# Two conditioned decoder layers: MLA with retention, cross-attention and feed-forward blocks

A Trainium2 kernel in Tile, and a series of changes to it. Each change is traced through the code, then its result is given.

The kernel works on 256 tokens as two 128-row tiles `xr[0]` and `xr[1]`, with most weight products formed from high and low F32R halves by three matmuls (`mm3`, or the same three written out). `unit` loads weights into a `raw` tile, ScalarE copies the high half into `wh`, VectorE subtracts to get `wl`, and TensorE accumulates in PSUM tiles of tag `acc`, `tr` or `at`. The modulation weights go through the same `raw` slots; three of their groups are queued in `ada_queue` and taken between projection units or after the last one. After the pools of `e1` close, `drive` runs one generator per token tile with the second `LAG` steps behind, so that both read one loaded unit. Tile orders all engines by the accesses to tiles and by the slots of each tag.

## The inputs

The reference program's inputs, by name, type and shape:

~~~text
x: float32 [1, 256, 1024]
c: float32 [1, 1024]
ctx: float32 [1, 256, 1024]
c_ctx: float32 [1024]
w_ada: float32 [1, 1024, 6144]
b_ada: float32 [1, 6144]
g_norm1: float32 [1, 1024]
w_in: float32 [1, 1024, 2592]
g_q: float32 [1, 256]
w_uq: float32 [1, 256, 768]
g_kv: float32 [1, 256]
w_ukv: float32 [1, 256, 1024]
ret_decay: float32 [1, 2, 4]
g_ret: float32 [1, 512]
w_out: float32 [1, 1024, 1024]
g_norm2: float32 [1, 1024]
w_up: float32 [1, 1024, 5632]
conv_w: float32 [1, 3, 5632]
conv_b: float32 [1, 5632]
w_down: float32 [1, 2816, 1024]
g_final: float32 [1024]
mem_2: float32 [1, 256, 1024]
w_in_2: float32 [1, 1024, 2816]
sinks_2: float32 [1, 8]
hgrn_lb_2: float32 [2, 512]
hgrn_onorm_2: float32 [1, 128]
w_out_2: float32 [1, 1024, 1024]
g_mix_pre_2: float32 [1, 1024]
g_mix_post_2: float32 [1, 1024]
g_mem_2: float32 [1, 1024]
g_x_pre_2: float32 [1, 1024]
g_x_post_2: float32 [1, 1024]
wq_x_2: float32 [1, 1024, 1024]
wk_x_2: float32 [1, 1024, 1024]
wv_x_2: float32 [1, 1024, 1024]
wo_x_2: float32 [1, 1024, 1024]
g_ffn_pre_2: float32 [1, 1024]
g_ffn_post_2: float32 [1, 1024]
w_gate_2: float32 [1, 1024, 2816]
w_up_2: float32 [1, 1024, 2816]
w_down_2: float32 [1, 2816, 1024]
~~~

## The kernel

This version passes the check below. Parts that the changes do not touch are left out, as marked.

~~~python
import math
from contextlib import ExitStack
import numpy as np
import concourse.bass as bass
import concourse.tile as tile
from concourse import mybir
F32 = mybir.dt.float32
F32R = mybir.dt.float32r
BF16 = mybir.dt.bfloat16
U32 = mybir.dt.uint32
AF = mybir.ActivationFunctionType
ALU = mybir.AluOpType
AX = mybir.AxisListType
PSUM = bass.MemoryType.PSUM
P = 128
T = 256
D = 1024
KD = D // P
FF = 2816
KF = FF // P
EPS = 1e-6
LAG = 6
FM_COLS = {}
# ... lines 24 to 29 left out
NFM = _o
ROW_COLS = {}
_o = 0
for _n, _w in (("g_ret", 512), ("onorm", 128), ("sinks", 8), ("ret_decay", 8), ("g_final", 1024),
               ("g_mix_post", 1024), ("g_x_post", 1024), ("g_ffn_post", 1024), ("b_ada", 6144)):
    ROW_COLS[_n] = (_o, _o + _w)
    _o += _w
NROW = _o
CST = {}
_o = 0
for _n, _w in (("ident", 128), ("mcos", 64), ("msin", 64), ("rcos", 128), ("rsin", 256), ("wexp", 4),
               ("rpos", 384), ("rneg", 384), ("ipos", 256)):
    CST[_n] = (_o, _o + _w)
    _o += _w
# ... lines 44 to 51 left out
def body(tc, A, out):
    nc = tc.nc
    es = ExitStack()
    with es:
        _body(nc, tc, A, out, es)
def _body(nc, tc, A, out, es):
    pool = lambda name, bufs=1, **kw: es.enter_context(tc.tile_pool(name=name, bufs=bufs, **kw))
    cp = pool("cp")
    ps = pool("ps", space=PSUM)
    sm = pool("sm", bufs=6)
    per = pool("per")
    def acc_tile():
        return ps.tile([P, 512], F32, tag="acc", name="acc", bufs=4)
    def tr_tile():
        return ps.tile([P, 512], F32, tag="tr", name="tr", bufs=2)
    def at_tile():
        return ps.tile([P, 512], F32, tag="at", name="at", bufs=2)
    def small(w=1, tag="sm", bufs=None):
        kw = {} if bufs is None else {"bufs": bufs}
        return sm.tile([P, w], F32, tag=f"{tag}{w}", name=f"{tag}{w}", **kw)
    fm = cp.tile([P, NFM], F32, name="fm")
    nc.sync.dma_start(fm, A["fm"])
    FM = lambda n, i=None: (fm[:, FM_COLS[n][0]:FM_COLS[n][1]] if i is None
                            else fm[:, FM_COLS[n][0] + i:FM_COLS[n][0] + i + 1])
    def bc_row(dst, name, a=0, b=None):
        o, e = ROW_COLS[name]
        e = e if b is None else o + b
        o = o + a
        nc.sync.dma_start(dst, A["rows"][0:1, o:e].broadcast_to([P, e - o]))
    mhalf = cp.tile([P, 8], F32, name="mhalf")
    nc.vector.memset(mhalf, -0.5)
    ones = cp.tile([P, P], F32, name="ones")
    nc.vector.memset(ones, 1.0)
    ident = cp.tile([P, P], F32, name="ident")
    nc.sync.dma_start(ident, A["cst1"][:, 0:128])
    junk = cp.tile([P, 512], BF16, name="junk")
    def finish_rstd(ss, n, w=1, mul=None):
        r = small(w, "rs")
        nc.gpsimd.tensor_scalar(out=r, in0=ss, scalar1=1.0 / n, scalar2=EPS, op0=ALU.mult, op1=ALU.add)
        nc.gpsimd.tensor_tensor(out=r, in0=r, in1=mhalf[:, 0:w], op=ALU.pow)
        return r
    def rms(parts, n):
        parts = [p[:, i:min(i + 512, p.shape[-1])] for p in parts for i in range(0, p.shape[-1], 512)]
        ss = small(len(parts), "ss")
        for i, a in enumerate(parts):
            w = a.shape[-1]
            nc.scalar.activation(junk[:, 0:w], a, AF.Square, accum_out=ss[:, i:i + 1])
        if len(parts) > 1:
            s1 = small(1, "ss")
            nc.vector.tensor_tensor(out=s1, in0=ss[:, 0:1], in1=ss[:, 1:2], op=ALU.add)
            ss = s1
        return finish_rstd(ss, n)
    def split_from(h, l, src):
        nc.scalar.copy(h, src)
        nc.vector.tensor_tensor(out=l, in0=src, in1=h.bitcast(F32), op=ALU.subtract)
    def transpose_split(src, dh, dl, nblk):
        for b in range(0, nblk, 4):
            m = min(4, nblk - b)
            t = tr_tile()
            for j in range(m):
                nc.tensor.transpose(t[:, j * P:(j + 1) * P], src[:, (b + j) * P:(b + j + 1) * P], ident)
            tv = t[:, 0:m * P].rearrange("p (j n) -> p j n", j=m)
            split_from(dh[:, b:b + m, :], dl[:, b:b + m, :], tv)
    class Xt:
        def __init__(self, pl, tag, nk, n, bufs):
            self.h = pl.tile([P, nk, n], F32R, tag=tag + "h", name=tag + "h", bufs=bufs)
            self.l = pl.tile([P, nk, n], F32R, tag=tag + "l", name=tag + "l", bufs=bufs)
        def half(self, t):
            return self.h[:, :, t * P:(t + 1) * P], self.l[:, :, t * P:(t + 1) * P]
    def mm3(accs, xh, xl, wh, wl, first, last):
        for i, a in enumerate(accs):
            nc.tensor.matmul(a, lhsT=xh, rhs=wh[i], start=first, stop=False)
        for i, a in enumerate(accs):
            nc.tensor.matmul(a, lhsT=xh, rhs=wl[i], start=False, stop=False)
        for i, a in enumerate(accs):
            nc.tensor.matmul(a, lhsT=xl, rhs=wh[i], start=False, stop=last)
    class Weights:
        def __init__(self, pl, nraw, nsplit):
            self.base, self.nraw, self.nsplit = pl, nraw, nsplit
            self.ext, self.next, self.n = None, 0, 0
        def extend(self, pl, nsplit):
            self.ext, self.next, self.n = pl, nsplit, 0
        def raw(self):
            return self.base.tile([P, 1024], F32, tag="raw", name="raw", bufs=self.nraw)
        def pair(self):
            n = self.n
            self.n += 1
            late = self.ext is not None and (n // self.next) % 2
            pl, tag, bufs = (self.ext, "x", self.next) if late else (self.base, "w", self.nsplit)
            return [pl.tile([P, 1024], F32R, tag=tag + c, name=tag + c, bufs=bufs) for c in "hl"]
        def unit(self, ap, nk, width, gains=None):
            n = nk * width
            raw = self.raw()
            wh, wl = self.pair()
            if nk == 1:
                nc.sync.dma_start(raw[:, 0:n], ap)
            else:
                nc.sync.dma_start(raw[:, 0:n].rearrange("p (k n) -> p k n", k=nk),
                                  ap.rearrange("(k p) n -> p k n", p=P))
            if gains is None:
                nc.scalar.copy(wh[:, 0:n], raw[:, 0:n])
                nc.vector.tensor_tensor(out=wl[:, 0:n], in0=raw[:, 0:n], in1=wh[:, 0:n].bitcast(F32),
                                        op=ALU.subtract)
            else:
                for k in range(nk):
                    s = slice(k * width, (k + 1) * width)
                    nc.scalar.activation(wh[:, s], raw[:, s], AF.Copy, scale=gains[k])
                    nc.vector.scalar_tensor_tensor(out=wl[:, s], in0=raw[:, s], scalar=gains[k],
                                                   in1=wh[:, s].bitcast(F32), op0=ALU.mult,
                                                   op1=ALU.subtract)
            return wh, wl
    class Unit:
        def __init__(self, W, ap, ks, width, gain=None):
            self.W, self.ap, self.ks, self.width, self.gain = W, ap, ks, width, gain
            self.t = None
        def get(self):
            if self.t is None:
                g = None if self.gain is None else [FM(self.gain, k) for k in self.ks]
                self.t = self.W().unit(self.ap, len(self.ks), self.width, g)
            return self.t
    def units_for(W, w, c0, width, K, gain=None):
        nk = max(1, min(K, 1024 // width))
        res = []
        for k in range(0, K, nk):
            res.append(Unit(W, w[k * P:(k + nk) * P, c0:c0 + width], list(range(k, k + nk)), width, gain))
        return res
    def gemm_unit(accs, xs, u, K):
        wh, wl = u.get()
        for j, k in enumerate(u.ks):
            o = j * u.width
            step = u.width if u.width <= 512 else 512
            whs = [wh[:, o + i:o + i + step] for i in range(0, u.width, step)]
            wls = [wl[:, o + i:o + i + step] for i in range(0, u.width, step)]
            mm3(accs, xs[0][:, k, :], xs[1][:, k, :], whs, wls, k == 0, k == K - 1)
    xr = [per.tile([P, D], F32, name=f"xr{t}") for t in range(2)]
    KV = lambda shape, dt=F32: per.tile(list(shape), dt, tag="kv", name="kv", bufs=4)
    kTm = [KV((P, 4, T)) for _ in range(2)]
    vm = [KV((P, D)) for _ in range(2)]
    A2 = per.tile([P, 8], F32, name="A2")
    B2 = per.tile([P, 8], F32, name="B2")
    XT = lambda: Xt(per, "xT", 8, T, 2)
    bct = lambda: per.tile([P, D], F32, tag="bc", name="bc", bufs=2)
    WP = Weights(pool("wp"), 4, 4)
    W = lambda: WP
    silc = cp.tile([P, 8, 2], F32, name="silc")
    nc.scalar.activation(silc.rearrange("p k s -> p s k"), fm[:, 0:16].rearrange("p (s k) -> p s k", s=2), AF.Silu)
    with ExitStack() as e1:
        p1 = lambda name, bufs=1: e1.enter_context(tc.tile_pool(name=name, bufs=bufs))
        s = p1("s1")
        S8 = lambda shape=(P, 8, T), dt=F32: s.tile(list(shape), dt, tag="s8", name="s8", bufs=4)
        S4 = lambda shape=(P, 1024), dt=F32: s.tile(list(shape), dt, tag="s4", name="s4", bufs=9)
        S2 = lambda shape=(P, 512), dt=F32: s.tile(list(shape), dt, tag="s2", name="s2", bufs=5)
        S1 = lambda shape=(P, 256), dt=F32: s.tile(list(shape), dt, tag="s1k", name="s1k", bufs=4)
        c1 = s.tile([P, NC1 - 128], F32, name="c1")
        C1 = lambda n: c1[:, CST[n][0] - 128:CST[n][1] - 128]
        memr = []
        for t in range(2):
            m = S4()
            nc.sync.dma_start(m, A["mem"][t * P:(t + 1) * P, :])
            memr.append(m)
        memT_h = S8(dt=F32R)
        memT_l = S8(dt=F32R)
        for t in range(2):
            r = rms([memr[t]], D)
            mn = S4()
            nc.scalar.activation(mn, memr[t], AF.Copy, scale=r)
            transpose_split(mn, memT_h[:, :, t * P:(t + 1) * P], memT_l[:, :, t * P:(t + 1) * P], 8)
        def ada_acc(g, eng=None):
            a = S4()
            nc.gpsimd.memset(a, 0.0)
            o = ROW_COLS["b_ada"][0] + g * 1024
            nc.sync.dma_start(a[0:1, :], A["rows"][0:1, o:o + 1024])
            return a
        def ada_unit(g, k, accs):
            raw = W().raw()
            nc.sync.dma_start(raw, A["w_ada"][k * P:(k + 1) * P, g * 1024:(g + 1) * 1024])
            for a, off in accs:
                nc.vector.scalar_tensor_tensor(out=a, in0=raw, scalar=silc[:, k, off:off + 1], in1=a,
                                               op0=ALU.mult, op1=ALU.add)
        def ada_fm(acc, dst):
            for b in range(0, 8, 4):
                t = tr_tile()
                for j in range(4):
                    nc.tensor.transpose(t[:, j * P:(j + 1) * P], acc[:, (b + j) * P:(b + j + 1) * P], ident)
                nc.vector.tensor_reduce(out=dst[:, b:b + 4], in_=t.rearrange("p (j n) -> p j n", j=4),
                                        axis=AX.X, op=ALU.add)
        def ada_bc(acc, dst):
            for i in range(2):
                t = tr_tile()
                nc.tensor.matmul(t, lhsT=ones, rhs=acc[:, i * 512:(i + 1) * 512], start=True, stop=True)
                nc.scalar.copy(dst[:, i * 512:(i + 1) * 512], t)
        def scale_gain(dst, sc, gname):
            nc.vector.scalar_tensor_tensor(out=dst, in0=sc, scalar=1.0, in1=FM(gname), op0=ALU.add, op1=ALU.mult)
        acc0 = [ada_acc(0), ada_acc(0)]
        mem_steps = []
        for g in range(2):
            st = {}
            def k_step(u, i, g=g, st=st):
                if i == 0:
                    st["acc"] = [acc_tile(), acc_tile()]
                wh, wl = u.get()
                for j, k in enumerate(u.ks):
                    for wt, xt, fl in ((wh, memT_h, 0), (wh, memT_l, 1), (wl, memT_h, 2)):
                        for b in range(4):
                            nc.tensor.matmul(st["acc"][b // 2][:, (b % 2) * T:(b % 2 + 1) * T],
                                             lhsT=wt[:, j * 512 + b * P:j * 512 + (b + 1) * P],
                                             rhs=xt[:, k, :], start=k == 0 and fl == 0 and b % 2 == 0,
                                             stop=k == 7 and fl == 2, skip_group_check=True)
                if i == 3:
                    for b in range(2):
                        nc.scalar.copy(kTm[g][:, b * 2:b * 2 + 2, :],
                                       st["acc"][b].rearrange("p (j n) -> p j n", j=2))
            for i, u in enumerate(units_for(W, A["wk_x"], g * 512, 512, 8, "g_mem")):
# ... lines 265 to 267 left out
            def v_step(u, i, g=g, st=st):
                if i == 0:
                    st["acc"] = [acc_tile(), acc_tile()]
                for t in range(2):
                    sl = slice(t * P, (t + 1) * P)
                    gemm_unit([st["acc"][t]], (memT_h[:, :, sl], memT_l[:, :, sl]), u, 8)
                    if i == 3:
                        nc.scalar.copy(vm[t][:, g * 512:(g + 1) * 512], st["acc"][t])
# ... lines 276 to 278 left out
        cnT = S8()
        def norm_T(src, dst, t):
            r = rms([src], D)
            n = S4()
            nc.scalar.activation(n, src, AF.Copy, scale=r)
            for b in range(0, 8, 4):
                tt = tr_tile()
                for j in range(4):
                    nc.tensor.transpose(tt[:, j * P:(j + 1) * P], n[:, (b + j) * P:(b + j + 1) * P], ident)
                nc.scalar.copy(dst[:, b:b + 4, t * P:(t + 1) * P], tt.rearrange("p (j n) -> p j n", j=4))
        sc_ps = [at_tile() for _ in range(2)]
        def ada_pe(k):
            raw = W().raw()
            nc.sync.dma_start(raw, A["w_ada"][k * P:(k + 1) * P, 1024:2048])
            for i in range(2):
                nc.tensor.matmul(sc_ps[i][0:2, :], lhsT=silc[:, k, :], rhs=raw[:, i * 512:(i + 1) * 512],
                                 start=k == 0, stop=k == 7)
        n_mem = 0
        for i in range(16):
# ... lines 298 to 315 left out
            if i == 6:
                for t in range(2):
                    norm_T(xr[t], xnT, t)
            if i == 9:
                for t in range(2):
                    norm_T(ctxr[t], cnT, t)
        scr = S4((2, 1024))
        for i in range(2):
            nc.scalar.copy(scr[:, i * 512:(i + 1) * 512], sc_ps[i][0:2, :])
        sct = tr_tile()
        for k in range(8):
            nc.tensor.transpose(sct[:, 2 * k:2 * k + 2], scr[:, k * P:(k + 1) * P], ident[0:2, 0:2])
        sc1 = small(16, "sc1", 1)
        for i in range(2):
            nc.vector.tensor_tensor(out=sc1[:, i * 8:i * 8 + 8], in0=sct[:, 0:16].rearrange("p (k s) -> p k s", s=2)[:, :, i],
                                    in1=FM("b_sc1"), op=ALU.add)
        def mod_split(xnT, acc_sh, sc, nm):
            sh = small(8, "mod" + nm, 1)
            ada_fm(acc_sh, sh)
            scale_gain(sc, sc, "g_norm1")
            X = XT()
            for k in range(8):
                nc.vector.tensor_scalar(out=xnT[:, k, :], in0=xnT[:, k, :], scalar1=sc[:, k:k + 1],
                                        scalar2=sh[:, k:k + 1], op0=ALU.mult, op1=ALU.add)
                if k % 4 == 3:
                    q = slice(k - 3, k + 1)
                    split_from(X.h[:, q, :], X.l[:, q, :], xnT[:, q, :])
            return X
        hx = mod_split(xnT, acc0[0], sc1[:, 0:8], "x")
        mem_steps[10]()
        mem_steps[11]()
        hc = mod_split(cnT, acc0[1], sc1[:, 8:16], "c")
        rdec = cp.tile([P, 8], F32, name="rdec")
        bc_row(rdec, "ret_decay")
        lg = cp.tile([P, 8], F32, name="lg")
        nc.scalar.activation(lg, rdec, AF.Exp)
        nc.vector.tensor_scalar(out=lg, in0=lg, scalar1=-1.0, scalar2=None, op0=ALU.mult)
        wst = cp.tile([P, 2, 2, 4], F32, name="wst")
        for d in range(2):
            for jc in range(2):
                nc.vector.tensor_scalar(out=wst[:, d, jc, :], in0=lg[:, d * 4:d * 4 + 4],
                                        scalar1=C1("wexp")[:, d * 2 + jc:d * 2 + jc + 1], scalar2=None, op0=ALU.mult)
        nc.scalar.activation(wst, wst, AF.Exp)
        rqT = S4((P, 4, T))
        rkT = S4((P, 4, T))
        vx = S4((P, 2, 512))
        vc = S4((P, 2, 512))
        kcf = S4((P, 2, 512))
        kcb = S4((P, 2, 512))
        ada_queue = [(g, k) for g in (2, 4, 3) for k in range(8)]
        ada_cur = {}
        gt1 = bct()
        def ada_tick(n=1):
            for _ in range(n):
                if not ada_queue:
                    return
                g, k = ada_queue.pop(0)
                if k == 0:
                    ada_cur[g] = ada_acc(g)
                ada_unit(g, k, [(ada_cur[g], 0)])
                if k == 7:
                    a = ada_cur[g]
                    if g == 2:
                        ada_bc(a, gt1)
                    elif g == 3:
                        ada_fm(a, B2)
                    else:
                        ada_fm(a, A2)
                        scale_gain(A2, A2, "g_norm2")
        def proj(c0, width, toks, ticks=(1, 0)):
            us = units_for(W, A["w_in"], c0, width, 8)
            accs = [[acc_tile()] for _ in toks]
            for i, u in enumerate(us):
                for a, xs in zip(accs, toks):
                    gemm_unit([a[0][:, 0:width]], xs, u, 8)
                ada_tick(ticks[i % 2])
            return [a[0] for a in accs]
        TX = [hx.half(0), hx.half(1)]
        TC = [hc.half(0), hc.half(1)]
        def ret_rope(acc, t, dstT):
            t1 = S2()
            t2 = S2()
            av = acc.rearrange("p (h s n) -> p h s n", h=4, s=2)
            t1v = t1.rearrange("p (h s n) -> p (h s) n", h=4, s=2)
            t2v = t2.rearrange("p (h s n) -> p h s n", h=4, s=2)
            cosb = C1("rcos")[:, t * 64:(t + 1) * 64].unsqueeze(1).broadcast_to([P, 8, 64])
            nc.vector.tensor_tensor(out=t1v, in0=acc.rearrange("p (h n) -> p h n", h=8), in1=cosb, op=ALU.mult)
            for sd in range(2):
                sn = C1("rsin")[:, t * 128 + sd * 64:t * 128 + (sd + 1) * 64].unsqueeze(1).broadcast_to([P, 4, 64])
                nc.vector.tensor_tensor(out=t2v[:, :, sd, :], in0=av[:, :, 1 - sd, :], in1=sn, op=ALU.mult)
            nc.vector.tensor_tensor(out=t1, in0=t1, in1=t2, op=ALU.add)
            tt = tr_tile()
            for h in range(4):
                nc.tensor.transpose(tt[:, h * P:(h + 1) * P], t1[:, h * P:(h + 1) * P], ident)
            nc.scalar.copy(dstT[:, :, t * P:(t + 1) * P], tt.rearrange("p (h n) -> p h n", h=4))
        for i in range(12, 16):
            mem_steps[i]()
# ... lines 413 to 435 left out
        kpe = s.tile([P, 4, 32], F32, name="kpe")
        for t in range(2):
# ... lines 438 to 445 left out
            transpose_split(cq, cqT_h[:, :, t * P:(t + 1) * P], cqT_l[:, :, t * P:(t + 1) * P], 2)
        def rope32(dst, src, t, nh):
            cb = C1("mcos")[:, t * 32:(t + 1) * 32]
            sb = C1("msin")[:, t * 32:(t + 1) * 32]
            t1 = S1((P, nh, 32))
            t2 = S1((P, nh, 2, 2, 8))
            nc.vector.tensor_tensor(out=t1, in0=src, in1=cb.unsqueeze(1).broadcast_to([P, nh, 32]), op=ALU.mult)
            sv = src.rearrange("p h (r s e) -> p h r s e", r=2, s=2)
            sn = sb.rearrange("p (r s e) -> p r s e", r=2, s=2)
            for sd in range(2):
                nc.vector.tensor_tensor(out=t2[:, :, :, sd, :], in0=sv[:, :, :, 1 - sd, :],
                                        in1=sn[:, :, sd, :].unsqueeze(1).broadcast_to([P, nh, 2, 8]), op=ALU.mult)
            nc.vector.tensor_tensor(out=dst, in0=t1, in1=t2.rearrange("p h r s e -> p h (r s e)"), op=ALU.add)
# ... lines 459 to 520 left out
        SC = 96.0 ** -0.5
# ... lines 522 to 550 left out
        mla_half(0)
        accs = proj(1056, 512, TX + TC, (2, 1))
        for t in range(2):
            ret_rope(accs[t], t, rkT)
        for t in range(2):
            for d, dst in ((0, kcf), (1, kcb)):
                nc.vector.tensor_tensor(out=dst[:, t, :].rearrange("p (h e) -> p h e", h=4),
                                        in0=accs[2 + t].rearrange("p (h e) -> p h e", h=4),
                                        in1=wst[:, d, t, :].unsqueeze(2).broadcast_to([P, 4, P]), op=ALU.mult)
        accs = proj(1568, 512, TX + TC, (2, 1))
        for t in range(2):
            nc.scalar.copy(vx[:, t, :], accs[t])
        for t in range(2):
            nc.scalar.copy(vc[:, t, :], accs[2 + t])
        mla_half(1)
        KS = 128.0 ** -0.5
        yn = S4((P, 2, 512))
        cr = S4()
        nc.sync.dma_start(cr, A["cst1"][:, NC1:NCST1])
        ipos = cr[:, 768:1024]
        ineg = S1()
        nc.vector.tensor_scalar(out=ineg, in0=ipos, scalar1=-1.0, scalar2=float(T + 1), op0=ALU.mult, op1=ALU.add)
        for h in range(4):
            hs = slice(h * P, (h + 1) * P)
            st = at_tile()
            for d, kc_ in ((0, kcf), (1, kcb)):
                for jc in range(2):
                    nc.tensor.matmul(st[:, d * P:(d + 1) * P], lhsT=kc_[:, jc, hs], rhs=vc[:, jc, hs],
                                     start=jc == 0, stop=jc == 1)
            sts = S1()
            nc.scalar.copy(sts, st[:, 0:256])
            qf = S1()
            qb = S1()
            nc.scalar.activation(qf, ipos, AF.Exp, scale=lg[:, h:h + 1])
            nc.scalar.activation(qb, ineg, AF.Exp, scale=lg[:, 4 + h:5 + h])
            nc.vector.tensor_tensor(out=qf, in0=qf, in1=rqT[:, h, :], op=ALU.mult)
            nc.vector.tensor_tensor(out=qb, in0=qb, in1=rqT[:, h, :], op=ALU.mult)
            ds_ = S2((P, 384))
            nc.vector.tensor_scalar(out=ds_, in0=cr[:, 384:768], scalar1=lg[:, 4 + h:5 + h], scalar2=None, op0=ALU.mult)
            nc.vector.scalar_tensor_tensor(out=ds_, in0=cr[:, 0:384], scalar=lg[:, h:h + 1], in1=ds_,
                                           op0=ALU.mult, op1=ALU.add)
            nc.scalar.activation(ds_, ds_, AF.Exp)
            at = at_tile()
            for jc in range(2):
                nc.tensor.matmul(at[:, jc * T:(jc + 1) * T], lhsT=rkT[:, h, jc * P:(jc + 1) * P], rhs=rqT[:, h, :],
                                 start=True, stop=True)
            aw = S2((P, 2, T))
            for jc in range(2):
# ... lines 599 to 604 left out
            for t in range(2):
                ts_ = slice(t * P, (t + 1) * P)
                y = yp[:, ts_]
                nc.tensor.matmul(y, lhsT=aw[:, 0, ts_], rhs=vx[:, 0, hs], start=True, stop=False)
                nc.tensor.matmul(y, lhsT=aw[:, 1, ts_], rhs=vx[:, 1, hs], start=False, stop=False)
                nc.tensor.matmul(y, lhsT=qf[:, ts_], rhs=sts[:, 0:P], start=False, stop=False)
                nc.tensor.matmul(y, lhsT=qb[:, ts_], rhs=sts[:, P:2 * P], start=False, stop=True)
            for t in range(2):
                nc.vector.bn_stats(out=bn[:, t * 6:t * 6 + 6], in_=yp[:, t * P:(t + 1) * P])
                nc.vector.bn_aggr(out=mv[:, t * 2:t * 2 + 2], in_=bn[:, t * 6:t * 6 + 6])
            rs = small(2, "grs", 2)
            nc.gpsimd.tensor_scalar(out=rs, in0=mv.rearrange("p (h s) -> p h s", s=2)[:, :, 1], scalar1=KS * KS,
                                    scalar2=EPS, op0=ALU.mult, op1=ALU.add)
            nc.gpsimd.tensor_tensor(out=rs, in0=rs, in1=mhalf[:, 0:2], op=ALU.pow)
            nc.gpsimd.tensor_scalar(out=rs, in0=rs, scalar1=KS, scalar2=None, op0=ALU.mult)
            for t in range(2):
                nc.vector.tensor_scalar(out=yn[:, t, hs], in0=yp[:, t * P:(t + 1) * P], scalar1=mv[:, 2 * t:2 * t + 1],
                                        scalar2=rs[:, t:t + 1], op0=ALU.subtract, op1=ALU.mult)
        gret = S2()
        bc_row(gret, "g_ret")
        accs = proj(2080, 512, TX, (0, 0))
        for t in range(2):
            gate = S2()
            nc.scalar.activation(gate, accs[t], AF.Silu)
            nc.vector.tensor_tensor(out=gate, in0=gate, in1=gret, op=ALU.mult)
            nc.vector.tensor_tensor(out=yn[:, t, :], in0=yn[:, t, :], in1=gate, op=ALU.mult)
            transpose_split(yn[:, t, :], oX.h[:, 4:8, t * P:(t + 1) * P], oX.l[:, 4:8, t * P:(t + 1) * P], 4)
        ada_tick(100)
    WP.extend(pool("wx"), 4)
    s2 = pool("s2")
    G4 = lambda shape=(P, 1024), dt=F32: s2.tile(list(shape), dt, tag="g4", name="g4", bufs=11)
    S2 = lambda shape=(P, 512), dt=F32: s2.tile(list(shape), dt, tag="t2", name="t2", bufs=3)
    c2 = s2.tile([P, NCST2], F32, name="c2")
    nc.sync.dma_start(c2, A["cst2"])
    C2 = lambda n: c2[:, CST2[n][0]:CST2[n][1]]
    shared = {}
    def once(name, f):
        if name not in shared:
            shared[name] = f()
        return shared[name]
    def drive(gens, lag):
        g0, g1 = gens
        n = 0
        live0 = live1 = True
        while live0 or live1:
            if live0:
                live0 = next(g0, "end") != "end"
            n += 1
            if live1 and (n > lag or not live0):
                live1 = next(g1, "end") != "end"
    def gemm(units, xs, K, nacc, width=512):
        accs = [acc_tile() for _ in range(nacc)]
        for u in units:
            gemm_unit([a[:, 0:width] for a in accs], xs, u, K)
            yield
        return accs
# ... lines 661 to 663 left out
    def seg1(t):
        accs = yield from gemm(wout_units, oX.half(t), 8, 2)
        for i in range(2):
            c = slice(i * 512, (i + 1) * 512)
            tmp = S2()
            nc.vector.tensor_tensor(out=tmp, in0=accs[i], in1=gt1[:, c], op=ALU.mult)
            nc.vector.tensor_tensor(out=xr[t][:, c], in0=xr[t][:, c], in1=tmp, op=ALU.add)
        r = rms([xr[t]], D)
        xn = G4()
        nc.scalar.activation(xn, xr[t], AF.Copy, scale=r)
        for b in range(0, 8, 4):
            tt = tr_tile()
            for j in range(4):
                nc.tensor.transpose(tt[:, j * P:(j + 1) * P], xn[:, (b + j) * P:(b + j + 1) * P], ident)
            hf = S2()
            for j in range(4):
                nc.vector.tensor_scalar(out=hf[:, j * P:(j + 1) * P], in0=tt[:, j * P:(j + 1) * P],
                                        scalar1=A2[:, b + j:b + j + 1], scalar2=B2[:, b + j:b + j + 1],
                                        op0=ALU.mult, op1=ALU.add)
            sl = (slice(None), slice(b, b + 4), slice(t * P, (t + 1) * P))
            split_from(h2.h[sl], h2.l[sl], hf.rearrange("p (j n) -> p j n", j=4))
        yield
        for part in range(2):
            a, = yield from gemm(up0_units[part], h2.half(t), 8, 1)
            u0 = once(f"u0{part}", lambda: G4((P, 2, 512)))
            nc.scalar.copy(u0[:, t, :], a)
    drive([seg1(0), seg1(1)], LAG)
    gt2 = bct()
    def conv_block(acc, f, dst):
        nc.scalar.activation(dst, acc, AF.Identity, scale=FM("conv1", f), bias=FM("conv_b", f))
        nc.vector.scalar_tensor_tensor(out=dst[:, 1:T], in0=acc[:, 0:T - 1], scalar=FM("conv0", f),
                                       in1=dst[:, 1:T], op0=ALU.mult, op1=ALU.add)
        nc.vector.scalar_tensor_tensor(out=dst[:, 0:T - 1], in0=acc[:, 1:T], scalar=FM("conv2", f),
                                       in1=dst[:, 0:T - 1], op0=ALU.mult, op1=ALU.add)
    def ffn_up(g):
        width = 512 if g < 5 else 256
        nb = width // P
        ya = G4((P, 4, T))
        yg = G4((P, 4, T))
        for part, dst in ((0, ya), (1, yg)):
            accs = [(tr_tile if part == 0 else at_tile)() for _ in range(nb // 2)]
            if g == 0:
                for b in range(nb):
                    for t in range(2):
                        nc.tensor.transpose(accs[b // 2][:, (b % 2) * T + t * P:(b % 2) * T + (t + 1) * P],
                                            shared[f"u0{part}"][:, t, b * P:(b + 1) * P], ident)
            for u in units_for(W, A["w_up"], part * FF + g * 512, width, 8) if g else ():
                wh, wl = u.get()
                for j, k in enumerate(u.ks):
                    for wt, xt, fl in ((wh, h2.h, 0), (wh, h2.l, 1), (wl, h2.h, 2)):
                        for b in range(nb):
                            nc.tensor.matmul(accs[b // 2][:, (b % 2) * T:(b % 2 + 1) * T],
                                             lhsT=wt[:, j * width + b * P:j * width + (b + 1) * P],
                                             rhs=xt[:, k, :], start=k == 0 and fl == 0 and b % 2 == 0,
                                             stop=k == 7 and fl == 2, skip_group_check=True)
            for b in range(nb):
                conv_block(accs[b // 2][:, (b % 2) * T:(b % 2 + 1) * T], part * KF + g * 4 + b, dst[:, b, :])
        nc.scalar.activation(yg[:, 0:nb, :], yg[:, 0:nb, :], AF.Silu)
        nc.vector.tensor_tensor(out=ya[:, 0:nb, :], in0=ya[:, 0:nb, :], in1=yg[:, 0:nb, :], op=ALU.mult)
        hh = G4((P, 4, T), F32R)
        hl = G4((P, 4, T), F32R)
        split_from(hh[:, 0:nb, :], hl[:, 0:nb, :], ya[:, 0:nb, :])
        return hh, hl
    def ffn_down(u, t, hT, accs):
        k = u.ks[0]
        hh, hl = hT[k // 4]
        sl = slice(t * P, (t + 1) * P)
        wh, wl = u.get()
        mm3(accs, hh[:, k % 4, sl], hl[:, k % 4, sl], [wh[:, 0:512], wh[:, 512:1024]],
            [wl[:, 0:512], wl[:, 512:1024]], k == 0, k == KF - 1)
    acc5 = [None]
    def ada5(k):
        if k == 0:
            acc5[0] = G4()
            nc.gpsimd.memset(acc5[0], 0.0)
            o = ROW_COLS["b_ada"][0] + 5 * 1024
            nc.sync.dma_start(acc5[0][0:1, :], A["rows"][0:1, o:o + 1024])
        raw = W().raw()
        nc.sync.dma_start(raw, A["w_ada"][k * P:(k + 1) * P, 5 * 1024:6 * 1024])
        nc.vector.scalar_tensor_tensor(out=acc5[0], in0=raw, scalar=silc[:, k, 0:1], in1=acc5[0],
                                       op0=ALU.mult, op1=ALU.add)
        if k == 7:
            for i in range(2):
                t = tr_tile()
                nc.tensor.matmul(t, lhsT=ones, rhs=acc5[0][:, i * 512:(i + 1) * 512], start=True, stop=True)
                nc.scalar.copy(gt2[:, i * 512:(i + 1) * 512], t)
    wdown_units = units_for(W, A["w_down"], 0, 1024, KF)
    hT1 = []
    dacc = [[acc_tile(), acc_tile()] for _ in range(2)]
    for g in range(6):
        hT1.append(ffn_up(g))
        if 1 <= g < 5:
            for u in wdown_units[4 * g - 4:4 * g]:
                for t in range(2):
                    ffn_down(u, t, hT1, dacc[t])
            if g < 3:
                for k in range(4 * g - 4, 4 * g):
                    ada5(k)
    ones_w2 = {
        "w_in": [units_for(W, A["w_in_2"], c0, w, 8, "g_mix_pre")
                 for c0, w in ((0, 512), (512, 256), (768, 512), (1280, 512), (1792, 512), (2304, 512))],
        "w_out": units_for(W, A["w_out_2"], 0, 1024, 8),
        "wq": units_for(W, A["wq_x"], 0, 1024, 8, "g_x_pre"),
        "wo": units_for(W, A["wo_x"], 0, 1024, 8),
        "gate": [units_for(W, A["w_gate"], g * 512, 512 if g < 5 else 256, 8, "g_ffn_pre") for g in range(6)],
        "up": [units_for(W, A["w_up2"], g * 512, 512 if g < 5 else 256, 8, "g_ffn_pre") for g in range(6)],
        "down": units_for(W, A["w_down2"], 0, 1024, KF),
    }
    bcs = {}
    def bc_once(name):
        if name not in bcs:
            bcs[name] = bct()
            bc_row(bcs[name], name)
        return bcs[name]
    onb = s2.tile([P, P], F32, name="onb")
    bc_row(onb, "onorm")
    snk = s2.tile([P, 8], F32, name="snk")
    bc_row(snk, "sinks")
    lbd = cp.tile([P, 8], F32, name="lbd")
    l0, l1 = FM("lb0"), FM("lb1")
    lmx = cp.tile([P, 4], F32, name="lmx")
# ... lines 785 to 790 left out
    lb = cp.tile([P, 4], F32, name="lb")
    lbm = cp.tile([P, 4], F32, name="lbm")
    nc.vector.tensor_tensor(out=lb, in0=lbd[:, 0:4], in1=lmx, op=ALU.mult)
    nc.vector.tensor_scalar(out=lbm, in0=lb, scalar1=-1.0, scalar2=1.0, op0=ALU.mult, op1=ALU.add)
    ATs = s2.tile([P, 512], F32, name="ATs")
    nc.gpsimd.memset(ATs, 0.0)
    def pair():
        g4 = G4()
        return g4[:, 0:512], g4[:, 512:1024]
    def post_norm(t, accs, gname):
        r = rms(accs, D)
        g = bc_once(gname)
        for i in range(2):
            c = slice(i * 512, (i + 1) * 512)
            tmp = S2()
            nc.vector.scalar_tensor_tensor(out=tmp, in0=accs[i], scalar=r, in1=g[:, c], op0=ALU.mult, op1=ALU.mult)
            nc.vector.tensor_tensor(out=xr[t][:, c], in0=xr[t][:, c], in1=tmp, op=ALU.add)
    def state():
        a, b = G4(), G4()
        return ([a[:, 0:512], a[:, 512:1024], b[:, 0:512]], b[:, 512:768],
                b[:, 768:1024].rearrange("p (c n) -> p c n", c=2))
# ... lines 812 to 903 left out
    def hgrn3(t, yh, gh):
        ts_ = slice(t * P, (t + 1) * P)
        nc.vector.tensor_tensor(out=yh, in0=yh, in1=gh, op=ALU.mult)
        yX = once("yX", XT)
        transpose_split(yh, yX.h[:, 4:8, ts_], yX.l[:, 4:8, ts_], 4)
# ... lines 909 to 1099 left out
    def ang(p, dim):
        inv = (f(10000.0) ** (-np.arange(0, dim, 2, dtype=f) / f(dim))).astype(f)
        return (p.astype(f)[:, None] * inv[None, :]).astype(f)
# ... lines 1103 to 1153 left out
def kernel(**inputs):
# ... lines 1155 to 1159 left out
    for name, a in _layout(inputs).items():
        arrays[f"in_{name}_dram"] = a
        aps[name] = nc.dram_tensor(f"in_{name}_dram", a.shape, mybir.dt.from_np(a.dtype), kind="ExternalInput").ap()
    out = nc.dram_tensor("out_0_dram", (T, D), F32, kind="ExternalOutput").ap()
# ... lines 1164 to 1168 left out
~~~

## The check

Each version is built for the chip and then run in the instruction-level simulator with its race detector on. The run must end, and the outputs must be finite and agree with the reference within bounds. A version can fail by a data race (a PSUM bank conflict among them), a semaphore race, a deadlock, NaN or inf, wrong values, a read of memory that it has not written, or a refusal by the build. The simulator fills memory that was never written with NaN and refuses most reads of bytes that still belong to an earlier tile. Tile gives a tile its slot at its first write; tiles of one tag take their slots in the order in which the code first writes them, while other ready work may be reordered; a deadlock over slots is found when the kernel is built.

## Change 1, to the kernel above

~~~diff
--- before.py
+++ after.py
@@ -142,7 +142,8 @@
         def unit(self, ap, nk, width, gains=None):
             n = nk * width
             raw = self.raw()
-            wh, wl = self.pair()
+            wh, _wl = self.pair()
+            wl = raw.bitcast(F32R)
             if nk == 1:
                 nc.sync.dma_start(raw[:, 0:n], ap)
             else:
@@ -582,7 +583,8 @@
             qf = S1()
             qb = S1()
             nc.scalar.activation(qf, ipos, AF.Exp, scale=lg[:, h:h + 1])
-            nc.scalar.activation(qb, ineg, AF.Exp, scale=lg[:, 4 + h:5 + h])
+            nc.vector.tensor_scalar(out=qb, in0=ipos, scalar1=-1.0, scalar2=float(T + 1), op0=ALU.mult, op1=ALU.add)
+            nc.scalar.activation(qb, qb, AF.Exp, scale=lg[:, 4 + h:5 + h])
             nc.vector.tensor_tensor(out=qf, in0=qf, in1=rqT[:, h, :], op=ALU.mult)
             nc.vector.tensor_tensor(out=qb, in0=qb, in1=rqT[:, h, :], op=ALU.mult)
             ds_ = S2((P, 384))
@@ -622,7 +624,7 @@
                                         scalar2=rs[:, t:t + 1], op0=ALU.subtract, op1=ALU.mult)
         gret = S2()
         bc_row(gret, "g_ret")
-        accs = proj(2080, 512, TX, (0, 0))
+        accs = proj(2080, 512, TX, (2, 2))
         for t in range(2):
             gate = S2()
             nc.scalar.activation(gate, accs[t], AF.Silu)
~~~

The change makes `wl` an F32R view of `raw` in `unit`, recomputes `qb` from `ipos` per head before an in-place `Exp`, and moves ticks of `ada_tick` into the last `proj`. Two things are to be checked: whether the four `raw` slots cover every `wl` still awaited while `drive` runs its generators `LAG` steps apart, and whether each in-place `qb` holds the values `ineg` supplied.

`unit` now returns `raw.bitcast(F32R)` as `wl`, so a `raw` slot stays taken until the last matmul that reads `wl`. `Unit.get` stores its tiles, and both `seg1` generators read them. Step m of `seg1(1)` is written after step m + 6 of `seg1(0)`. `seg1(0)` spends steps 1 to 8 on `wout_units`, step 9 on the norm, and steps 10 to 13 on the four units of `up0_units[0]`, which fill the four `raw` slots.

Step 14 loads the first unit of `up0_units[1]` and needs a fifth slot. The four are released by steps 10 to 13 of `seg1(1)`, the first of which is written after step 16 of `seg1(0)`. Those matmuls open a new `acc` tile. Tiles of one tag are first written in code order, so the `acc` tile opened in step 14 must come before it. Its first matmul needs the load that is waiting. The circle is closed.

The in-place `qb` is sound: `tensor_scalar` writes 257 - `ipos`, as `ineg` held, and Tile orders `Exp` behind it. The build still stops at the `raw` load.

Verdict: it deadlocks.

Result: the version deadlocked.

~~~text
DeadlockException: Deadlock detected!
Tile raw_2635 (needed by I-2638, InstDMACopy from kernel.py::150) is waiting for a slot of tag 'raw' (without tag= or offset=, a tile's tag is its name) of pool 'wp' (bufs=4); all of that tag's slots are held by raw_2560, raw_2578, raw_2596, raw_2614.
If the tiles on a line above must be live at the same time, raise bufs= for their tag or give some of them another tag.
  line 1166, in kernel: with _tile.TileContext(nc) as tc:
~~~

## Change 2, to the kernel above

~~~diff
--- before.py
+++ after.py
@@ -568,8 +568,6 @@
         cr = S4()
         nc.sync.dma_start(cr, A["cst1"][:, NC1:NCST1])
         ipos = cr[:, 768:1024]
-        ineg = S1()
-        nc.vector.tensor_scalar(out=ineg, in0=ipos, scalar1=-1.0, scalar2=float(T + 1), op0=ALU.mult, op1=ALU.add)
         for h in range(4):
             hs = slice(h * P, (h + 1) * P)
             st = at_tile()
@@ -582,7 +580,8 @@
             qf = S1()
             qb = S1()
             nc.scalar.activation(qf, ipos, AF.Exp, scale=lg[:, h:h + 1])
-            nc.scalar.activation(qb, ineg, AF.Exp, scale=lg[:, 4 + h:5 + h])
+            nc.vector.tensor_scalar(out=qb, in0=ipos, scalar1=-1.0, scalar2=float(T + 1), op0=ALU.mult, op1=ALU.add)
+            nc.scalar.activation(qb, qb, AF.Exp, scale=lg[:, 4 + h:5 + h])
             nc.vector.tensor_tensor(out=qf, in0=qf, in1=rqT[:, h, :], op=ALU.mult)
             nc.vector.tensor_tensor(out=qb, in0=qb, in1=rqT[:, h, :], op=ALU.mult)
             ds_ = S2((P, 384))
~~~

The change drops the shared `ineg` tile and computes the same affine function of `ipos` into `qb` for each head, followed by an in-place `Exp`. Two things are to be checked: whether `qb` holds the completed affine result when `Exp` reads it, and whether the four `s1k` slots are released in time for `sts`, `qf` and `qb` of every head.

In each head VectorE writes all 256 columns of `qb` as -1.0 times `ipos` plus `float(T + 1)`, which is the formula that filled `ineg`. The `Exp` on ScalarE names `qb` as its input, so Tile puts a semaphore wait between the two engines. Its output is the same tile element for element, and the following `tensor_tensor` with `rqT[:, h, :]` reads `qb` and waits for `Exp` in turn. `ipos` lies in `cr`, which `qf` and `ds_` read in all four heads anyway, so it is intact each time.

Tag `s1k` has four slots. A head takes three: `sts`, `qf`, `qb`. Their last readers are the `y` matmuls of that head, which stand before the next head's first request. The next `sts` takes the fourth slot, and the next `qf` waits only for matmuls earlier in the code, whose operands never depend on the later head. `rope32` reads its `t1` and `t2` within the call. Each of these slot waits points backwards, so they close no circle.

Verdict: it passes the check.

Result: the version passed the check.

## Change 3, on top of change 2

This one passes the check and is taken as given; a later change starts from it.

~~~diff
--- before.py
+++ after.py
@@ -58,7 +58,7 @@
     pool = lambda name, bufs=1, **kw: es.enter_context(tc.tile_pool(name=name, bufs=bufs, **kw))
     cp = pool("cp")
     ps = pool("ps", space=PSUM)
-    sm = pool("sm", bufs=6)
+    sm = pool("sm", bufs=3)
     per = pool("per")
     def acc_tile():
         return ps.tile([P, 512], F32, tag="acc", name="acc", bufs=4)
@@ -191,7 +191,7 @@
     B2 = per.tile([P, 8], F32, name="B2")
     XT = lambda: Xt(per, "xT", 8, T, 2)
     bct = lambda: per.tile([P, D], F32, tag="bc", name="bc", bufs=2)
-    WP = Weights(pool("wp"), 4, 4)
+    WP = Weights(pool("wp"), 5, 4)
     W = lambda: WP
     silc = cp.tile([P, 8, 2], F32, name="silc")
     nc.scalar.activation(silc.rearrange("p k s -> p s k"), fm[:, 0:16].rearrange("p (s k) -> p s k", s=2), AF.Silu)
@@ -201,7 +201,7 @@
         S8 = lambda shape=(P, 8, T), dt=F32: s.tile(list(shape), dt, tag="s8", name="s8", bufs=4)
         S4 = lambda shape=(P, 1024), dt=F32: s.tile(list(shape), dt, tag="s4", name="s4", bufs=9)
         S2 = lambda shape=(P, 512), dt=F32: s.tile(list(shape), dt, tag="s2", name="s2", bufs=5)
-        S1 = lambda shape=(P, 256), dt=F32: s.tile(list(shape), dt, tag="s1k", name="s1k", bufs=4)
+        S1 = lambda shape=(P, 256), dt=F32: s.tile(list(shape), dt, tag="s1k", name="s1k", bufs=3)
         c1 = s.tile([P, NC1 - 128], F32, name="c1")
         C1 = lambda n: c1[:, CST[n][0] - 128:CST[n][1] - 128]
         memr = []
@@ -232,9 +232,9 @@
             for b in range(0, 8, 4):
                 t = tr_tile()
                 for j in range(4):
-                    nc.tensor.transpose(t[:, j * P:(j + 1) * P], acc[:, (b + j) * P:(b + j + 1) * P], ident)
-                nc.vector.tensor_reduce(out=dst[:, b:b + 4], in_=t.rearrange("p (j n) -> p j n", j=4),
-                                        axis=AX.X, op=ALU.add)
+                    nc.tensor.matmul(t[:, j:j + 1], lhsT=acc[:, (b + j) * P:(b + j + 1) * P], rhs=ones[:, 0:1],
+                                     start=True, stop=True)
+                nc.vector.tensor_copy(dst[:, b:b + 4], t[:, 0:4])
         def ada_bc(acc, dst):
             for i in range(2):
                 t = tr_tile()
@@ -335,8 +335,12 @@
             scale_gain(sc, sc, "g_norm1")
             X = XT()
             for k in range(8):
-                nc.vector.tensor_scalar(out=xnT[:, k, :], in0=xnT[:, k, :], scalar1=sc[:, k:k + 1],
-                                        scalar2=sh[:, k:k + 1], op0=ALU.mult, op1=ALU.add)
+                if k % 2:
+                    nc.scalar.activation(xnT[:, k, :], xnT[:, k, :], AF.Identity, scale=sc[:, k:k + 1],
+                                         bias=sh[:, k:k + 1])
+                else:
+                    nc.vector.tensor_scalar(out=xnT[:, k, :], in0=xnT[:, k, :], scalar1=sc[:, k:k + 1],
+                                            scalar2=sh[:, k:k + 1], op0=ALU.mult, op1=ALU.add)
                 if k % 4 == 3:
                     q = slice(k - 3, k + 1)
                     split_from(X.h[:, q, :], X.l[:, q, :], xnT[:, q, :])
@@ -362,9 +366,10 @@
         vc = S4((P, 2, 512))
         kcf = S4((P, 2, 512))
         kcb = S4((P, 2, 512))
-        ada_queue = [(g, k) for g in (2, 4, 3) for k in range(8)]
+        ada_queue = [(g, k) for g in (2, 4, 3, 5) for k in range(8)]
         ada_cur = {}
         gt1 = bct()
+        gt2 = bct()
         def ada_tick(n=1):
             for _ in range(n):
                 if not ada_queue:
@@ -377,12 +382,14 @@
                     a = ada_cur[g]
                     if g == 2:
                         ada_bc(a, gt1)
+                    elif g == 5:
+                        ada_bc(a, gt2)
                     elif g == 3:
                         ada_fm(a, B2)
                     else:
                         ada_fm(a, A2)
                         scale_gain(A2, A2, "g_norm2")
-        def proj(c0, width, toks, ticks=(1, 0)):
+        def proj(c0, width, toks, ticks=(1, 0), mid=None):
             us = units_for(W, A["w_in"], c0, width, 8)
             accs = [[acc_tile()] for _ in toks]
             for i, u in enumerate(us):
@@ -621,7 +628,7 @@
                                         scalar2=rs[:, t:t + 1], op0=ALU.subtract, op1=ALU.mult)
         gret = S2()
         bc_row(gret, "g_ret")
-        accs = proj(2080, 512, TX, (0, 0))
+        accs = proj(2080, 512, TX, (2, 2))
         for t in range(2):
             gate = S2()
             nc.scalar.activation(gate, accs[t], AF.Silu)
@@ -687,7 +694,6 @@
             u0 = once(f"u0{part}", lambda: G4((P, 2, 512)))
             nc.scalar.copy(u0[:, t, :], a)
     drive([seg1(0), seg1(1)], LAG)
-    gt2 = bct()
     def conv_block(acc, f, dst):
         nc.scalar.activation(dst, acc, AF.Identity, scale=FM("conv1", f), bias=FM("conv_b", f))
         nc.vector.scalar_tensor_tensor(out=dst[:, 1:T], in0=acc[:, 0:T - 1], scalar=FM("conv0", f),
@@ -730,22 +736,6 @@
         wh, wl = u.get()
         mm3(accs, hh[:, k % 4, sl], hl[:, k % 4, sl], [wh[:, 0:512], wh[:, 512:1024]],
             [wl[:, 0:512], wl[:, 512:1024]], k == 0, k == KF - 1)
-    acc5 = [None]
-    def ada5(k):
-        if k == 0:
-            acc5[0] = G4()
-            nc.gpsimd.memset(acc5[0], 0.0)
-            o = ROW_COLS["b_ada"][0] + 5 * 1024
-            nc.sync.dma_start(acc5[0][0:1, :], A["rows"][0:1, o:o + 1024])
-        raw = W().raw()
-        nc.sync.dma_start(raw, A["w_ada"][k * P:(k + 1) * P, 5 * 1024:6 * 1024])
-        nc.vector.scalar_tensor_tensor(out=acc5[0], in0=raw, scalar=silc[:, k, 0:1], in1=acc5[0],
-                                       op0=ALU.mult, op1=ALU.add)
-        if k == 7:
-            for i in range(2):
-                t = tr_tile()
-                nc.tensor.matmul(t, lhsT=ones, rhs=acc5[0][:, i * 512:(i + 1) * 512], start=True, stop=True)
-                nc.scalar.copy(gt2[:, i * 512:(i + 1) * 512], t)
     wdown_units = units_for(W, A["w_down"], 0, 1024, KF)
     hT1 = []
     dacc = [[acc_tile(), acc_tile()] for _ in range(2)]
@@ -755,9 +745,6 @@
             for u in wdown_units[4 * g - 4:4 * g]:
                 for t in range(2):
                     ffn_down(u, t, hT1, dacc[t])
-            if g < 3:
-                for k in range(4 * g - 4, 4 * g):
-                    ada5(k)
     ones_w2 = {
         "w_in": [units_for(W, A["w_in_2"], c0, w, 8, "g_mix_pre")
                  for c0, w in ((0, 512), (512, 256), (768, 512), (1280, 512), (1792, 512), (2304, 512))],
~~~

## Change 4, to the kernel above

~~~diff
--- before.py
+++ after.py
@@ -142,7 +142,8 @@
         def unit(self, ap, nk, width, gains=None):
             n = nk * width
             raw = self.raw()
-            wh, wl = self.pair()
+            wh, _wl = self.pair()
+            wl = raw.bitcast(F32R)
             if nk == 1:
                 nc.sync.dma_start(raw[:, 0:n], ap)
             else:
~~~

The change makes `wl` in `unit` an F32R view of the `raw` tile, so the residual overwrites the loaded weights and the second tile of `pair` goes unused. Two things are to be checked: whether `wh` has been formed from `raw` before the residual overwrites it, and whether four `raw` slots cover every `wl` still to be read when `drive` staggers its generators by `LAG`.

Without gains, `nc.scalar.copy(wh[:, 0:n], raw[:, 0:n])` reads `raw` first. The subtraction then takes `wh` as `in1`, so Tile starts it only after that copy has finished, and its output falls on `in0` element for element. With gains the same holds slice by slice. The residual is right.

`raw` now stays taken until the last matmul on `wl`. Both `seg1` generators read each stored unit, and step m of `seg1(1)` is written after step m + 6 of `seg1(0)`. The `wout_units` get through: the two `acc` tiles of `seg1(1)` follow those of `seg1(0)` directly, so its matmuls may move ahead of the loads.

Steps 10 to 13 of `seg1(0)` fill all four slots with `up0_units[0]`. Step 14 loads from `up0_units[1]` and waits for a slot. The releasing matmuls are steps 10 to 13 of `seg1(1)`, which open an `acc` tile written after step 16. First writes of `acc` keep code order, so the tile opened in step 14 goes first, and its first matmul needs the waiting load. Neither side can move.

Verdict: it deadlocks.

Result: the version deadlocked.

~~~text
DeadlockException: Deadlock detected!
Tile raw_2631 (needed by I-2634, InstDMACopy from kernel.py::150) is waiting for a slot of tag 'raw' (without tag= or offset=, a tile's tag is its name) of pool 'wp' (bufs=4); all of that tag's slots are held by raw_2556, raw_2574, raw_2592, raw_2610.
If the tiles on a line above must be live at the same time, raise bufs= for their tag or give some of them another tag.
  line 1165, in kernel: with _tile.TileContext(nc) as tc:
~~~

## Change 5, on top of change 3

~~~diff
--- before.py
+++ after.py
@@ -58,7 +58,7 @@
     pool = lambda name, bufs=1, **kw: es.enter_context(tc.tile_pool(name=name, bufs=bufs, **kw))
     cp = pool("cp")
     ps = pool("ps", space=PSUM)
-    sm = pool("sm", bufs=3)
+    sm = pool("sm", bufs=6)
     per = pool("per")
     def acc_tile():
         return ps.tile([P, 512], F32, tag="acc", name="acc", bufs=4)
@@ -191,7 +191,7 @@
     B2 = per.tile([P, 8], F32, name="B2")
     XT = lambda: Xt(per, "xT", 8, T, 2)
     bct = lambda: per.tile([P, D], F32, tag="bc", name="bc", bufs=2)
-    WP = Weights(pool("wp"), 5, 4)
+    WP = Weights(pool("wp"), 4, 4)
     W = lambda: WP
     silc = cp.tile([P, 8, 2], F32, name="silc")
     nc.scalar.activation(silc.rearrange("p k s -> p s k"), fm[:, 0:16].rearrange("p (s k) -> p s k", s=2), AF.Silu)
@@ -389,7 +389,7 @@
                     else:
                         ada_fm(a, A2)
                         scale_gain(A2, A2, "g_norm2")
-        def proj(c0, width, toks, ticks=(1, 0), mid=None):
+        def proj(c0, width, toks, ticks=(1, 0)):
             us = units_for(W, A["w_in"], c0, width, 8)
             accs = [[acc_tile()] for _ in toks]
             for i, u in enumerate(us):
~~~

The change sets the default `bufs` of `sm` back to six and the `raw` slots of `WP` back to four, and removes the parameter `mid` from `proj`. Two things are to be checked: whether four `raw` slots serve the loads of `unit` and `ada_unit` in their written order without a circular wait, and whether the pools fit in SBUF with six slots per default `sm` tag.

The readers of a `raw` tile stand directly behind its load: in `unit` the copy into `wh` and the subtraction into `wl`, in `ada_unit` the `scalar_tensor_tensor` per accumulator, in `ada_pe` two matmuls. A second `get` returns the stored pair and touches no `raw`. In the last `proj` one unit load and, while `ada_queue` lasts, two `ada_unit` loads alternate, each consumed before the next request. So at every call of `raw` no earlier tile has a reader further down, and a request waits only for earlier instructions. The copies also need a pair; under `LAG` six pairs plus the new one make seven, and `pair` has eight. `raw` adds no forward wait, and four slots suffice.

A `raw` slot is 1024 × 4 = 4 KiB, which the change gives back. `sm` at six and `raw` at four are the sizes of the kernel printed at the top. The version it starts from added no SBUF tag, still takes `gt2` from `bc`, and cut one `s1k` slot of 1 KiB, so at no point does the total exceed that kernel's. `mid` is never read in `proj`.

Verdict: it passes the check.

Result: the version passed the check.

## Change 6, to the kernel above

~~~diff
--- before.py
+++ after.py
@@ -201,7 +201,7 @@
         S8 = lambda shape=(P, 8, T), dt=F32: s.tile(list(shape), dt, tag="s8", name="s8", bufs=4)
         S4 = lambda shape=(P, 1024), dt=F32: s.tile(list(shape), dt, tag="s4", name="s4", bufs=9)
         S2 = lambda shape=(P, 512), dt=F32: s.tile(list(shape), dt, tag="s2", name="s2", bufs=5)
-        S1 = lambda shape=(P, 256), dt=F32: s.tile(list(shape), dt, tag="s1k", name="s1k", bufs=4)
+        S1 = lambda shape=(P, 256), dt=F32: s.tile(list(shape), dt, tag="s1k", name="s1k", bufs=3)
         c1 = s.tile([P, NC1 - 128], F32, name="c1")
         C1 = lambda n: c1[:, CST[n][0] - 128:CST[n][1] - 128]
         memr = []
@@ -232,9 +232,9 @@
             for b in range(0, 8, 4):
                 t = tr_tile()
                 for j in range(4):
-                    nc.tensor.transpose(t[:, j * P:(j + 1) * P], acc[:, (b + j) * P:(b + j + 1) * P], ident)
-                nc.vector.tensor_reduce(out=dst[:, b:b + 4], in_=t.rearrange("p (j n) -> p j n", j=4),
-                                        axis=AX.X, op=ALU.add)
+                    nc.tensor.matmul(t[:, j:j + 1], lhsT=acc[:, (b + j) * P:(b + j + 1) * P], rhs=ones[:, 0:1],
+                                     start=True, stop=True)
+                nc.vector.tensor_copy(dst[:, b:b + 4], t[:, 0:4])
         def ada_bc(acc, dst):
             for i in range(2):
                 t = tr_tile()
~~~

The change cuts the `s1k` slots from four to three and has `ada_fm` sum each block with a one-column matmul against `ones` instead of a transpose and a reduction. Two things are to be checked: whether the four one-column matmuls leave the right sums in `t[:, 0:4]`, and whether three slots hold `ineg`, `sts`, `qf` and `qb` over the spans in which they are needed.

Each matmul in `ada_fm` contracts 128 partitions of one block of `acc` with `ones[:, 0:1]` and writes the column sums into `t[:, j:j + 1]`. All four have `start=True` in one bank. The Trainium skill's page "PSUM — Partial Sum Buffer" says that such a matmul clears status bits and keeps the data, so the earlier columns survive. Nothing accumulates later, and `tensor_copy` reads all four afterwards. The sums are right.

Tag `s1k` now has three slots. `ineg` is written before the loop and read by the `Exp` into `qb` in all four heads. In head 0 `sts` takes the second slot and `qf` the third, so `qb` must wait.

None of the three can be released. `ineg` has that waiting `Exp` as its first reader. `sts` is read by the matmul with `lhsT=qb[:, ts_]`, which needs `qb`. `qf` is last read for `t` = 1, and Tile keeps that matmul behind the `qb` matmul of `t` = 0, because both write `yp` in one bank. Each release needs `qb`, and `qb` needs a release.

Verdict: it deadlocks.

Result: the version deadlocked.

~~~text
DeadlockException: Deadlock detected!
Tile wh_2400 (needed by I-2403, InstTensorCopy from kernel.py::152) is waiting for a slot of tag 'wh' (without tag= or offset=, a tile's tag is its name) of pool 'wp' (bufs=4); all of that tag's slots are held by wh_2275, wh_2293, wh_2311, wh_2329.
Tile raw_2447 (needed by I-2450, InstDMACopy from kernel.py::147) is waiting for a slot of tag 'raw' (without tag= or offset=, a tile's tag is its name) of pool 'wp' (bufs=4); all of that tag's slots are held by raw_2399, raw_2411, raw_2423, raw_2435.
Tile s1k_2102 (needed by I-2104, InstActivation from kernel.py::585) is waiting for a slot of tag 's1k' (without tag= or offset=, a tile's tag is its name) of pool 's1' (bufs=3); all of that tag's slots are held by s1k_2092, s1k_2099, s1k_2101.
[cut]
~~~
